# A change to a kernel

A Trainium2 kernel in Tile. Each change is traced through the code before it is run; then its result is given, and at the end why.

## The inputs

From the reference program:

~~~python
D_MODEL = 1024
BATCH = 1
SEQ = 1024
DEPTH = 1
CHUNK = 64
LEFT_CHUNKS = 8
BAND = (LEFT_CHUNKS + 1) * CHUNK
ATT_HEADS = 8
ATT_HEAD_DIM = 64
ATT_WIDTH = ATT_HEADS * ATT_HEAD_DIM
MAX_REL_DIST = 128
SGU_CHUNK = 128
SGU_GROUPS = 4
SGU_WIDTH = 512
SGU_GROUP_DIM = SGU_WIDTH // SGU_GROUPS
N_BRANCHES = 2
IN_WIDTH = 3 * ATT_WIDTH + 2 * SGU_WIDTH + N_BRANCHES * D_MODEL
D_FF = -(-(8 * D_MODEL) // (3 * 256)) * 256
EPS = 1e-6
_first_inputs = first_inputs
_narrow_inputs = first_inputs
D_PLE = 256
M_HEADS = 4
M_HEAD_DIM = 128
M_WIDTH = M_HEADS * M_HEAD_DIM
M_CONV = 5
M_CHUNK = 64
N_GATE = 4 * M_HEADS
A_HEADS = 8
A_KV_HEADS = 2
A_HEAD_DIM = 64
A_WIDTH = A_HEADS * A_HEAD_DIM
A_KV_WIDTH = A_KV_HEADS * A_HEAD_DIM
A_GROUP = A_HEADS // A_KV_HEADS
WINDOW = 128
A_BLOCK = 128
MIX_WIDTH = M_WIDTH + A_WIDTH
IN_WIDTH_2 = 4 * M_WIDTH + N_GATE + A_WIDTH + 2 * A_KV_WIDTH
D_FF_2 = ((-(-8 * D_MODEL // 3) + 255) // 256) * 256
ALPHA = (2 * DEPTH) ** 0.25
KW = 16
def setup_inputs(seed=0):
    out = dict(first_inputs(seed))
    for name, value in second_inputs(seed + 1).items():
        if name != "x":
            out[name + "_2"] = value
    for name, value in third_inputs(seed + 2).items():
        if name != "x":
            out[name + "_3"] = value
    return out
def setup_inputs(seed=0):
    import zlib
    import numpy as np
    out = dict(_drawn_inputs(seed))
    spreads = {}
    factors = {'conv_b_2': 35.832}
    for name, (base, spread) in spreads.items():
        noise = np.random.default_rng([zlib.crc32(name.encode()), seed]).standard_normal(out[name].shape)
        drawn = base * np.exp(spread * noise) if base else spread * noise
        out[name] = __import__('jax').numpy.asarray(drawn.astype(out[name].dtype))
    for name, factor in factors.items():
        out[name] = (out[name] * factor).astype(out[name].dtype)
    return out
~~~

## The kernel

This version passes the check below. Parts that the changes do not touch are left out, as marked.

~~~python
import math
from contextlib import ExitStack
import numpy as np
import concourse.bass as bass
import concourse.tile as tile
from concourse import mybir
from concourse._compat import with_exitstack
F32 = mybir.dt.float32
F32R = mybir.dt.float32r
AF = mybir.ActivationFunctionType
ALU = mybir.AluOpType
AX = mybir.AxisListType
PSUM = bass.MemoryType.PSUM
DRAM = bass.MemoryType.DRAM
P = 128
S = 1024
D = 1024
NT = S // P
KD = D // P
HS = S // 2
F_TILES = 2816 // P
LAST = 4
BIG = 1e30
EPS = 1e-6
@with_exitstack
def kernel_body(ctx: ExitStack, tc: tile.TileContext, a, out, blocks=(1, 2, 3)):
    nc = tc.nc
    mm = nc.tensor.matmul
    act = nc.scalar.activation
    stt = nc.vector.scalar_tensor_tensor
    tt = nc.vector.tensor_tensor
    ts = nc.vector.tensor_scalar
    def pool(name, bufs=1, space=None, side=None, c=ctx):
        kw = {} if space is None else {"space": space}
        if side:
            kw["side"] = side
        if space is not DRAM:
            kw["reuse_waits"] = "tile"
        return c.enter_context(tc.tile_pool(name=name, bufs=bufs, **kw))
    def f(ap):
        return ap.bitcast(F32)
    def row_bcast(src, n, off=0):
        return bass.AP(tensor=src.tensor, offset=src.offset + off, ap=[[0, P], [1, n]])
# ... lines 44 to 47 left out
    sq_c = const.tile([P, 4, P], F32, name="sq_c")
    nc.scalar.dma_start(sq_c, a["squares"])
    ident = sq_c[:, 0]
    mhalf = const.tile([P, 1], F32, name="mhalf")
    nc.vector.memset(mhalf, -0.5)
    eps_c = const.tile([P, 1], F32, name="eps_c")
    nc.vector.memset(eps_c, EPS)
    cols = const.tile([P, a["cols"].shape[1]], F32, name="cols")
    nc.scalar.dma_start(cols, a["cols"])
    COL = a["col_at"]
    half = const.tile([P, COL["halved"]], F32, name="half")
    nc.vector.tensor_scalar(out=half, in0=cols[:, 0:COL["halved"]], scalar1=0.5, scalar2=None, op0=ALU.mult)
    def col(name, i, src=None):
        o = COL[name] + i
        return (cols if src is None else src)[:, o:o + 1]
    def weight(src, pl=wp, bufs=4):
        raw = wp.tile([P, 1024], F32, name="w_raw", tag="w_raw", bufs=2)
        nc.sync.dma_start(raw, src)
        hi = pl.tile([P, 1024], F32R, name="w_hi", tag="w_hi", bufs=bufs)
        lo = pl.tile([P, 1024], F32R, name="w_lo", tag="w_lo", bufs=bufs)
        nc.vector.tensor_copy(hi, raw)
        nc.gpsimd.tensor_tensor(out=lo, in0=raw, in1=f(hi), op=ALU.subtract)
        return hi, lo
    def mm3(out_, terms, start=True, stop=True):
        n = len(terms)
        for i, ((lh, ll), (rh, rl)) in enumerate(terms):
            mm(out_, lh, rh, start=start and i == 0, stop=False)
            mm(out_, lh, rl, start=False, stop=False)
            mm(out_, ll, rh, start=False, stop=stop and i == n - 1)
    lane, turn = ["any"], [0]
    def mmtile(tag=None, bufs=2, shape=(P, 512)):
        if tag is None:
            tag = lane[0]
            if tag == "any":
                turn[0] += 1
                tag = ("mm", "mf", "mm")[turn[0] % 3]
            bufs = {"mm": 2, "mf": 1, "co": 3}[tag]
            if tag == "co":
                return pl_s[0].tile(list(shape), F32, name=tag, tag=tag, bufs=bufs)
        return ps.tile(list(shape), F32, name=tag, tag=tag, bufs=bufs)
    class on:
        def __init__(self, name):
            self.name = name
        def __enter__(self):
            self.old, lane[0] = lane[0], self.name
        def __exit__(self, *_):
            lane[0] = self.old
    def kslice(w, k, n=P):
        return tuple(t[:, k * n:(k + 1) * n] for t in w)
    def xslice(x, k, c0, c1):
        return tuple(t[:, k, c0:c1] for t in x)
    def fm(w, xh, nk=KD, k0=0, pt=None, start=True, stop=True):
        pt = mmtile() if pt is None else pt
        mm3(pt, [(kslice(w, k0 + k), xslice(xh, k, 0, HS)) for k in range(nk)], start, stop)
        return pt
    def split(hi, lo, src, scale=1.0, bias=None, eng=nc.vector):
        if bias is None:
            act(out=hi, in_=src, func=AF.Copy, scale=scale)
            if scale == 1.0:
                eng.tensor_tensor(out=lo, in0=src, in1=f(hi), op=ALU.subtract)
            else:
                stt(out=lo, in0=src, scalar=scale, in1=f(hi), op0=ALU.mult, op1=ALU.subtract)
        else:
            act(out=hi, in_=src, func=AF.Identity, bias=bias)
            stt(out=lo, in0=src, scalar=bias, in1=f(hi), op0=ALU.add, op1=ALU.subtract)
    def rstd_of(pl, ssum, n, eps, tag="rstd"):
        r = pl.tile([P, 1], F32, name=tag, tag=tag, bufs=4)
        ts(out=r, in0=ssum, scalar1=1.0 / n, scalar2=eps, op0=ALU.mult, op1=ALU.add)
        nc.gpsimd.tensor_tensor(out=r, in0=r, in1=mhalf, op=ALU.pow)
        return r
    def to_fm(xn, x_fm, t, nk=KD):
        hi, lo = x_fm[t // 4]
        c0 = (t % 4) * P
        for g in range(0, nk, 4):
            pt = mmtile("tr", 2)
            for j in range(4):
                nc.tensor.transpose(pt[:, j * P:(j + 1) * P], xn[:, (g + j) * P:(g + j + 1) * P], ident)
            pv = pt.rearrange("p (a b) -> p a b", a=4)
            split(hi[:, g:g + 4, c0:c0 + P], lo[:, g:g + 4, c0:c0 + P], pv)
    def rms_rows(pl, xt, gain, dst, tag="junk"):
        junk = pl.tile([P, D], F32, name="junk", tag=tag, bufs=1)
        ssum = pl.tile([P, 1], F32, name="ssum", tag="ssum", bufs=4)
        act(out=junk, in_=xt, func=AF.Square, accum_out=ssum)
        r = rstd_of(pl, ssum, D, EPS)
        stt(out=dst, in0=xt, scalar=r, in1=gain, op0=ALU.mult, op1=ALU.mult)
    class Staged:
        def __init__(self, *stages):
            self.stages, self.at, self.items = stages, 0, []
        def __call__(self, *item):
            if item:
                self.items.append(item)
            for k in range(len(self.stages) - 1, -1, -1):
                if 0 <= self.at - k < len(self.items):
                    self.stages[k](*self.items[self.at - k])
            self.at += 1
        def flush(self):
            for _ in self.stages[1:]:
                self()
    class FM:
        def __init__(self, parts):
            self.at = [(p_, j) for p_ in parts for j in range(p_.shape[1])]
        def __getitem__(self, idx):
            p_, k, c = idx
            if isinstance(k, slice):
                part, j = self.at[k.start]
                return part[p_, j:j + k.stop - k.start, c]
            part, j = self.at[k]
            return part[p_, j, c]
    def four(t):
        return t.rearrange("p (k c) -> p k c", c=HS)
    def fm_half(unit, tag):
        return tuple(FM([four(unit(f"{tag}{j}{g}")) for g in range(2)]) for j in range(2))
    def units(pl, n, tag="unit"):
        def unit(name):
            return pl.tile([P, 2048], F32R, name=name, tag=tag, bufs=n)
        return unit
    def same(dst, src, hf):
        return dst[:, hf * HS:(hf + 1) * HS], src
    def to_grid(dst, src, hf):
        d = dst.rearrange("p (c r) -> p c r", r=16)[:, :, 8 * hf:8 * hf + 8]
        return d, src.rearrange("p (r c) -> p c r", r=8)
    def same_rev(dst, src, hf):
        return dst[:, (1 - hf) * HS:(2 - hf) * HS], src[:, ::-1]
    def to_grid_rev(dst, src, hf):
        d, s = to_grid(dst, src, 1 - hf)
        return d, s[:, ::-1, ::-1]
    def heads_q(dst, src, hf, bias=None, view=same, eng=nc.vector):
        for h in range(2):
            o = 64 * h
            hi, sv = view(dst[o:o + 64, h], src[o:o + 64], hf)
            lo, _ = view(dst[64 - o:128 - o, h], src[o:o + 64], hf)
            split(hi, lo, sv, bias=None if bias is None else bias[o:o + 64], eng=eng)
    def heads_k(dst, dlo, src, hf, bias=None, view=same, dup=False):
        for h in range(2):
            o = 64 * h
            b = None if bias is None else bias[o:o + 64]
            hi, sv = view(dst[o:o + 64, h], src[o:o + 64], hf)
            if b is None:
                act(out=hi, in_=sv, func=AF.Copy)
            else:
                act(out=hi, in_=sv, func=AF.Identity, bias=b)
            other = view(dst[64 - o:128 - o, h], src[o:o + 64], hf)[0]
            if dup:
                nc.scalar.copy(other, hi)
            else:
                nc.gpsimd.tensor_copy(other, hi)
            for q in range(2) if dup else (h,):
                d, _ = view(dlo[64 * q:64 * q + 64, h] if dup else dlo[o:o + 64], src[o:o + 64], hf)
                if b is None:
                    tt(out=d, in0=sv, in1=f(hi), op=ALU.subtract)
                else:
                    stt(out=d, in0=sv, scalar=b, in1=f(hi), op0=ALU.add, op1=ALU.subtract)
    def heads_v(dst, vt, nb=NT):
        for g in range(0, nb, 4):
            pt = mmtile("tr", 2)
            for j in range(4):
                nc.tensor.transpose(pt[:, j * P:(j + 1) * P], vt[:, (g + j) * P:(g + j + 1) * P], ident)
            pv = pt.rearrange("p (b h d) -> p h b d", b=4, h=2)
            split(dst[:, :, g:g + 4, 0:64], dst[:, :, g:g + 4, 64:128], pv)
    def attend(*args, **kw):
        for _ in attend_steps(*args, **kw):
            pass
    def attend_steps(pl, qs, qh, ks, kl, vs, bias_of, blocks_of, dst_of, smax=640, sink=None,
               act_norm=False, deep=False, rev=False):
        extra = 1 if sink is not None else 0
        for u in range(NT // 2):
# ... lines 214 to 216 left out
            if not act_norm:
                pth, ptl = (pl.tile([P, nb, 2 * P], F32R, name=n, tag=n, bufs=1) for n in ("pth", "ptl"))
            else:
                pth, ptl = (wp.tile([P, nb, 2 * P], F32R, name=n, tag=n, bufs=4) for n in ("w_hi", "w_lo"))
            for z in range(2):
# ... lines 222 to 226 left out
                sp = pl_s[0].tile([P, np_, 512], F32, name="sp", tag="sp", bufs=(3 if deep else 2) if smax < 512 else 1)
# ... lines 228 to 234 left out
                st = pl.tile([P, smax + extra], F32, name="st", tag="st", bufs=3 if act_norm else 2)
                nmax = pl.tile([P, 1], F32, name="nmax", tag="nmax", bufs=4)
# ... lines 237 to 243 left out
                ssum = pl.tile([P, 1], F32, name="ssum", tag="ssum", bufs=4)
# ... lines 245 to 259 left out
            pv = mmtile("mm", 2)[:, :2 * P] if deep else pl_s[0].tile([P, 2 * P], F32, name="pv", tag="pv", bufs=1)
# ... lines 261 to 269 left out
            part = pl.tile([64, 2 * P], F32, name="part", tag="part", bufs=1)
# ... lines 271 to 278 left out
    def ffn(pl, x_fm, acc, w_in, w_out, before_last, done, group=2):
        pend = None
        def up(fi):
            at = tuple(pl.tile([P, S], F32R, name=f"act_{j}", tag=f"act_{j}", bufs=4) for j in ("hi", "lo"))
            wg, wu = weight(w_in[fi]), weight(w_in[F_TILES + fi])
            for hf in range(2):
                g = fm(wg, x_fm[hf])
                u = fm(wu, x_fm[hf])
                sg = pl.tile([P, HS], F32, name="sg", tag="sg", bufs=1)
# ... lines 288 to 293 left out
        def down(fis, ats, done=None):
            ws = [weight(w_out[fi]) for fi in fis]
            for t in range(NT):
                for n in range(2):
                    pt = mmtile()
                    mm3(pt, [(tuple(x[:, t * P:(t + 1) * P] for x in at), kslice(w, n, 512))
                             for at, w in zip(ats, ws)])
                    h = acc[t][:, n * 512:(n + 1) * 512]
                    tt(out=h, in0=h, in1=pt, op=ALU.add)
                if done:
                    done(t)
# ... lines 305 to 316 left out
    def tm(x_fm, t, ws, c0=0, n=512, nk=2, width=512, pt=None, start=True, stop=True, k0=0):
        pt = mmtile() if pt is None else pt
        hi, lo = x_fm[t // 4]
        r = slice((t % 4) * P, (t % 4 + 1) * P)
        terms = []
        for j, w in enumerate(ws):
            for k in range(nk):
                kk = k0 + j * nk + k
                terms.append(((hi[:, kk, r], lo[:, kk, r]),
                              tuple(x[:, k * width + c0:k * width + c0 + n] for x in w)))
        mm3(pt[:, :n], terms, start, stop)
        return pt
    def block1(x_src, begin, finish):
# ... lines 330 to 332 left out
        def new_fm(tag):
            return [fm_half(unit, f"{tag}{hf}") for hf in range(2)]
# ... lines 335 to 337 left out
        attT = rp.tile([P, 4, S], F32, name="attT")
        with ExitStack() as c:
            np1 = pool("norm1", c=c)
            gain = np1.tile([P, D], F32, name="gain")
            for t in range(NT):
                xt = np1.tile([P, D], F32, name="xt", tag="xt", bufs=4)
# ... lines 344 to 346 left out
                xn = np1.tile([P, D], F32, name="xn", tag="xn", bufs=2)
                rms_rows(np1, xt, gain, xn)
                to_fm(xn, x_fm, t)
        gates_d = dram.tile([16, P, S], F32, name="gates_d")
        with ExitStack() as c:
# ... lines 352 to 354 left out
            for hp in range(4):
# ... lines 356 to 359 left out
                kl = ap_.tile([P, S], F32R, name="kl", tag="kl", bufs=2)
                vt = ap_.tile([P, S], F32, name="vt", tag="vt", bufs=1)
# ... lines 362 to 368 left out
                for h in range(2):
                    hd = 2 * hp + h
                    bias = ap_.tile([P, 640], F32, name="bias", tag="bias", bufs=2)
# ... lines 372 to 375 left out
                    nc.vector.memset(bias[0:64, 0:64], -BIG)
                    def dst_of(u, src, hp=hp, h=h):
                        return attT[64 * h:64 * h + 64, hp, u * 256:(u + 1) * 256], src
                    attend(ap_, qs[:, h], qs[64 * h:64 * h + 64, h], ks[:, h], kl[64 * h:64 * h + 64],
                           vs[:, h], lambda t: bias[:, (4 - min(t, 4)) * P:],
                           lambda t: (max(0, t - 4), t + 1), dst_of, rev=True)
                for ci in ((0, 1, 2), (3, 4, 5, 6), (7, 8, 9, 10), (11, 12, 13, 14, 15))[hp]:
                    wg = weight(a["w_in"][16 + ci])
                    for hf in range(2):
                        with on("mf"):
                            pt = fm(wg, x_fm[hf])
                        go = ap_.tile([P, HS], F32, name="go", tag="go", bufs=2)
# ... lines 388 to 391 left out
        with ExitStack() as c:
            sp_ = pool("sgu", c=c)
            bs_b = sp_.tile([P, 512], F32, name="bs_b")
            nc.scalar.dma_start(bs_b, row_bcast(a["sgu_b"], 512))
            lg = sp_.tile([P, 512], F32, name="lg")
            nc.scalar.dma_start(lg, row_bcast(a["sgu_norm_gain"], 512))
            lb = sp_.tile([P, 512], F32, name="lb")
            nc.scalar.dma_start(lb, row_bcast(a["sgu_norm_bias"], 512))
            wsT = sp_.tile([P, 4, P], F32, name="wsT")
# ... lines 401 to 404 left out
            vln = sp_.tile([P, NT, 512], F32, name="vln")
            uT = sp_.tile([P, 4, S], F32, name="uT")
# ... lines 407 to 416 left out
            for g in range(4):
                for hf in range(2):
# ... lines 419 to 422 left out
                    mx = sp_.tile([P, 4, P], F32, name="mx", tag="mx", bufs=2)
# ... lines 424 to 429 left out
        with ExitStack() as c:
            bp = pool("br", c=c)
            att_u = [tuple(bp.tile([P, 4, HS], F32R, name=f"att{hf}{j}") for j in range(2)) for hf in range(2)]
# ... lines 433 to 437 left out
            for ci in range(8):
                w = weight(a["w_br"][ci])
                for hf in range(2):
                    gs = []
                    for b in range(2):
                        g = bp.tile([P, HS], F32, name="gt", tag="gt", bufs=4)
# ... lines 444 to 454 left out
        h = [hp_.tile([P, D], F32, name=f"h{t}") for t in range(NT)]
        h_fm = new_fm("h1")
        with ExitStack() as c:
            np1 = pool("norm2", c=c)
            gain = np1.tile([P, D], F32, name="gain")
# ... lines 460 to 463 left out
            def norm(t):
                xns[t] = np1.tile([P, D], F32, name="xn", tag="xn", bufs=2)
                rms_rows(np1, h[t], gain, xns[t])
# ... lines 467 to 477 left out
        def before_last():
            mo.close()
            nxt.append(begin())
            np1 = pool("norm3", c=mp)
            gain = np1.tile([P, D], F32, name="gain")
            nc.scalar.dma_start(gain, row_bcast(a["norm_final"], D))
            nxt.append((np1, gain))
# ... lines 485 to 491 left out
    def layer_norm(pl, src, dst, n, eps, g, b):
        nch = (n + 511) // 512
        st = pl.tile([P, nch, 6], F32, name="bn_st", tag="bn_st", bufs=3)
        for i in range(nch):
            nc.vector.bn_stats(out=st[:, i], in_=src[:, i * 512:(i + 1) * 512])
        mv = pl.tile([P, 2], F32, name="bn_mv", tag="bn_mv", bufs=4)
        nc.vector.bn_aggr(out=mv, in_=st)
        r = rstd_of(pl, mv[:, 1:2], 1, eps, "lrstd")
        ts(out=dst, in0=src, scalar1=mv[:, 0:1], scalar2=r, op0=ALU.subtract, op1=ALU.mult)
        if g is not None:
            tt(out=dst, in0=dst, in1=g, op=ALU.mult)
            (nc.gpsimd if n == D else nc.vector).tensor_tensor(out=dst, in0=dst, in1=b, op=ALU.add)
    ALPHA = 2.0 ** 0.25
    x2_d = dram.tile([S, D], F32, name="x2_d")
    def begin2():
        st = ExitStack()
        unit = units(pool("m2", c=st), 8)
        return st, [fm_half(unit, f"x2{hf}") for hf in range(2)]
    def finish1(t, ht, nxt, pl):
        nc.sync.dma_start(x2_d[t * P:(t + 1) * P], ht)
        to_fm(ht, nxt[1], t)
    mix_d = dram.tile([4, P, S], F32, name="mix_d")
    pj_d = [dram.tile([P, S], F32, name=f"pj_d{j}") for j in range(6)]
    pp_d = dram.tile([2, NT, P, HS], F32, name="pp_d")
    rows_d = dram.tile([2, 8, S], F32, name="rows_d")
    dec_d = dram.tile([8, 8], F32, name="dec_d")
    late = []
    def flush():
        while late:
            nc.sync.dma_start(*late.pop(0))
    def gqa(unit, unitb, h):
        with ExitStack() as c:
            gp = pool("gqa", c=c)
            pl_s[0] = pool("s2", space=PSUM, c=c)
            far = gp.tile([P, 384], F32, name="far")
            nc.scalar.dma_start(far, a["far"])
            sink = gp.tile([P, 8], F32, name="sink")
            nc.scalar.dma_start(sink, row_bcast(a["attn_sink_2"], 8))
            ts(out=sink, in0=sink, scalar1=-1.0, scalar2=None, op0=ALU.mult)
            def staged(src):
                r = wp.tile([P, S], F32, name="w_raw", tag="w_raw", bufs=2)
                nc.sync.dma_start(r, src)
                return r
            def halves(x):
                return [x[:, hf * HS:(hf + 1) * HS] for hf in range(2)]
# ... lines 537 to 542 left out
            def load_q(hp):
                qs = two(gp.tile([P, 2048], F32R, name="qs", tag="qs", bufs=1) if hp % 2 else unitb("qs"))
                for hf, v in enumerate(halves(staged(pj_d[2 + hp]))):
                    heads_q(qs, v, hf, eng=nc.gpsimd if hp else nc.vector)
                return qs
# ... lines 548 to 553 left out
            for hp in range(4):
                aT = gp.tile([P, S], F32, name="aT", tag="aT", bufs=2)
                for hh in range(2):
                    hd = 2 * hp + hh
                    kv = hd // 4
                    bias = gp.tile([P, 384], F32, name="bias", tag="bias", bufs=2)
                    nc.gpsimd.tensor_scalar(out=bias, in0=far, scalar1=-(2.0 ** (2 - hd)), scalar2=None, op0=ALU.mult)
                    def bias_of(t):
                        return bias[:, (P if t == 0 else 0):(256 if t == NT - 1 else 384)]
                    def dst_of(u, src, aT=aT, hh=hh):
                        return aT[64 * hh:64 * hh + 64, u * 256:(u + 1) * 256], src
                    attend(gp, qs[:, hh], qs[64 * hh:64 * hh + 64, hh], ks[:, kv], kl[64 * hh:64 * hh + 64, kv],
# ... lines 566 to 582 left out
    def ple_proj(pl):
        p = [weight(a["p_2"][k]) for k in range(2)]
        for n in range(2):
            w = weight(a["w_ple_proj_2"][n, 0])
            for t in range(NT):
                pt = mmtile()
                mm3(pt, [(kslice(x, t), kslice(w, k, 512)) for k, x in enumerate(p)])
                o = pl.tile([P, HS], F32, name="pj", tag="pj", bufs=2)
                act(out=o, in_=pt, func=AF.Copy)
                nc.scalar.dma_start(pp_d[n, t], o)
    def mlstm(x_fm):
        rs = ExitStack()
        lc = pool("mcols", side="right", c=rs)
        acols = lc.tile([P, NT, 2, 4], F32, name="acols")
        wacols = lc.tile([P, NT, 2, 4], F32, name="wacols")
        emcols = lc.tile([P, NT, 2, 4], F32, name="emcols")
        dec = lc.tile([P, 2, 4, NT], F32, name="dec")
        KS = 128.0 ** -0.5
        with ExitStack() as c:
            rp = pool("rows", c=c)
            def row(name):
                return rp.tile([64, S], F32, name=name)
# ... lines 605 to 620 left out
            def scan(o, d0, d1, op0, op1):
                sc = nc.vector.tensor_tensor_scan
                sc(out=o[0:4], data0=d0[0:4], data1=d1[0:4], initial=0.0, op0=op0, op1=op1)
                r = slice(None, None, -1)
                sc(out=o[32:36, r], data0=d0[32:36, r], data1=d1[32:36, r], initial=0.0, op0=op0, op1=op1)
# ... lines 626 to 631 left out
            mp_ = rp.tile([64, NT], F32, name="mp_")
            ml = rp.tile([64, NT], F32, name="ml")
# ... lines 634 to 638 left out
            nc.vector.tensor_copy(ml[32:64], M3[32:64, :, 0])
            def to_cols(dst, src):
                pt = mmtile("tr", 2)
                for ci in range(NT):
                    nc.tensor.transpose(pt[:, ci * 64:(ci + 1) * 64], src[:, ci * P:(ci + 1) * P], ident[0:64, 0:64])
                nc.vector.tensor_copy(dst, pt.rearrange("p (c d r) -> p c d r", c=NT, d=2)[:, :, :, 0:4])
            def bc(x):
                return x.unsqueeze(2).to_broadcast([64, NT, P])
# ... lines 647 to 668 left out
        for tag, n, bufs in (("xp", S + 4, 2), ("qk", S, 3), ("th", S, 1), ("kw0", S, 1), ("kw1", S, 1)):
            lp.tile([P, n], F32, name=tag, tag=tag, bufs=bufs)
        vt = lp.tile([P, NT, 4, V1], F32, name="vt")
# ... lines 672 to 677 left out
        for h in range(4):
            qk = []
            for j in (h, 4 + h):
                w = weight(a["w_in_2"][j])
                xp = lp.tile([P, S + 4], F32, name="xp", tag="xp", bufs=2)
# ... lines 683 to 686 left out
                y = lp.tile([P, S], F32, name="qk", tag="qk", bufs=3)
                th = lp.tile([P, S], F32, name="th", tag="th", bufs=1)
# ... lines 689 to 698 left out
            st = [lp.tile([P, NT, V1], F32, name=f"st{d}", tag=f"st{d}") for d in range(2)]
            W = [lp.tile([P, S], F32, name=f"W{d}", tag=f"W{d}") for d in range(2)]
            qw = [lp.tile([P, S], F32, name=f"qw{d}", tag=f"qw{d}") for d in range(2)]
            kw = [lp.tile([P, S], F32, name=f"kw{d}", tag=f"kw{d}") for d in range(2)]
            hm = lp.tile([P, NT, P], F32, name="hm", tag="hm", bufs=1)
# ... lines 704 to 743 left out
            for d in range(2):
                zero = 0 if d == 0 else NT - 1
                for c0 in range(0, NT, 3):
# ... lines 747 to 754 left out
                    dn = lp.tile([P, 3], F32, name="dn", tag="dn", bufs=4)
# ... lines 756 to 761 left out
                    else:
                        h2 = lp.tile([P, 3, P], F32, name="h2", tag="h2", bufs=1)
# ... lines 764 to 766 left out
            so = lp.tile([P, S], F32, name="so", tag="so", bufs=2)
# ... lines 768 to 772 left out
            mv = lp.tile([P, NT, 2], F32, name="mv", tag="mv")
            rs_ = lp.tile([P, NT], F32, name="rs_", tag="rs_")
            for ci in range(NT):
                bs = lp.tile([P, 6], F32, name="bs", tag="bs", bufs=2)
# ... lines 777 to 783 left out
            hT = lp.tile([P, S], F32, name="hT", tag="hT", bufs=2)
# ... lines 785 to 792 left out
            for j in ((0, 1), (2,), (3,), (4, 5))[h]:
                w = weight(a["w_in_2"][(12, 13, 8, 9, 10, 11)[j]])
                for hf in range(2):
                    pj = lp.tile([P, HS], F32, name="pj", tag="pj", bufs=2)
# ... lines 797 to 803 left out
    def load_fm(r, src, nk, eng=nc.vector):
        for k in range(nk):
            for hf in range(2):
                hi, lo = (x[:, k, 0:HS] for x in r[hf])
                nc.sync.dma_start(f(lo), src[k][:, hf * HS:(hf + 1) * HS])
                act(out=hi, in_=f(lo), func=AF.Copy)
                eng.tensor_tensor(out=lo, in0=f(lo), in1=f(hi), op=ALU.subtract)
    def block2(x2, begin, finish):
# ... lines 812 to 819 left out
        h = [hp_.tile([P, D], F32, name=f"h{t}") for t in range(NT)]
        mix = gqa(unit, unitb, h)
        x_fm = [fm_half(u, "y2") for u in (unitb, unit)]
        with ExitStack() as c:
            np_ = pool("ln1", c=c)
            g, b = (np_.tile([P, D], F32, name=n) for n in ("lng", "lnb"))
# ... lines 826 to 828 left out
            def rows(t):
                for n, ws in enumerate(wss):
                    pt = tm(mix, t, ws)
                    hh = h[t][:, n * 512:(n + 1) * 512]
                    tt(out=hh, in0=hh, in1=pt, op=ALU.add)
            def cols_of(t):
                to_fm(h[t], x_fm, t)
                act(out=h[t], in_=h[t], func=AF.Copy, scale=ALPHA)
# ... lines 837 to 841 left out
        def before_last():
            mo.close()
            nxt.append(begin())
            np_ = pool("ln2", c=hs)
            g, b = (np_.tile([P, D], F32, name=n) for n in ("lng", "lnb"))
            nc.scalar.dma_start(g, row_bcast(a["ln2_g_2"], D))
            nc.scalar.dma_start(b, row_bcast(a["ln2_b_2"], D))
            nxt.append((np_, g, b))
        with ExitStack() as c:
            pp = pool("ple", c=c)
            for n in range(2):
                ws = [weight(a["w_ple_gate_2"][n, j]) for j in range(4)]
                for t in range(NT):
                    pb = pp.tile([P, HS], F32, name="pb", tag="pb", bufs=4)
                    nc.sync.dma_start(pb, pp_d[n, t])
                    pa = tm(x_fm, t, ws)
                    sg = pp.tile([P, HS], F32, name="sg", tag="sg", bufs=2)
                    act(out=sg, in_=pa, func=AF.Sigmoid)
                    tt(out=sg, in0=sg, in1=pb, op=ALU.mult)
                    hh = h[t][:, n * 512:(n + 1) * 512]
                    nc.gpsimd.tensor_tensor(out=hh, in0=hh, in1=sg, op=ALU.add)
        done = Staged(lambda t: layer_norm(nxt[1][0], h[t], h[t], D, 1e-5, *nxt[1][1:]),
                      *(lambda t, fn=fn: fn(t, h[t], nxt[0], nxt[1][0]) for fn in finish))
# ... lines 865 to 869 left out
    x3_d = dram.tile([S, D], F32, name="x3_d")
    y_d = dram.tile([KD, P, S], F32, name="y_d")
    z_d = dram.tile([KD, P, S], F32, name="z_d")
    cv_d = dram.tile([4, P, S], F32, name="cv_d")
    rpb_d = dram.tile([8, 16, 31 * 16], F32, name="rpb_d")
    g3, xn3 = [None], {}
    def begin3():
        st = ExitStack()
        unit = units(pool("m4", c=st), 8)
        return st, [fm_half(unit, f"x3{hf}") for hf in range(2)]
    def finish2(t, ht, nxt, pl):
        if t == 0:
            g3[0] = pl.tile([P, D], F32, name="g3")
            nc.scalar.dma_start(g3[0], row_bcast(a["ln_g_3"], D))
        nc.sync.dma_start(x3_d[t * P:(t + 1) * P], ht)
        xn3[t] = pl.tile([P, D], F32, name="xn", tag="xn", bufs=3)
        rms_rows(pl, ht, g3[0], xn3[t])
    def finish2_fm(t, ht, nxt, pl):
        to_fm(xn3.pop(t), nxt[1], t)
    def group_norm_gate(pl, items, tag="sq"):
        rs, zs = [], []
        for v, hf, k, gain, dst in items:
            sq = pl.tile([P, HS], F32, name="sq", tag=tag, bufs=1)
            act(out=sq, in_=v, func=AF.Square)
            pt = mmtile()
            mm(pt, sq_c[:, 1], sq, start=True, stop=True)
            z = pl.tile([P, HS], F32, name="z", tag="z", bufs=2)
            nc.scalar.dma_start(z, z_d[k, :, hf * HS:(hf + 1) * HS])
            r = pl.tile([P, HS], F32, name="gr", tag="gr", bufs=2)
            nc.vector.tensor_copy(r, pt)
            rs.append(r)
            zs.append(z)
        for r in rs:
            act(out=r, in_=r, func=AF.Ln, scale=1.0 / 64, bias=eps_c)
        for r in rs:
            act(out=r, in_=r, func=AF.Exp, scale=-0.5)
        for z in zs:
            th = pl.tile([P, HS], F32, name="sq", tag=tag, bufs=1)
            act(out=th, in_=z, func=AF.Tanh, scale=0.5)
            stt(out=z, in0=th, scalar=1.0, in1=z, op0=ALU.add, op1=ALU.mult)
        for (v, hf, k, gain, dst), r, z in zip(items, rs, zs):
            stt(out=r, in0=v, scalar=gain, in1=r, op0=ALU.mult, op1=ALU.mult)
            if dst is None:
                nc.gpsimd.tensor_tensor(out=r, in0=r, in1=z, op=ALU.mult)
                nc.sync.dma_start(y_d[k, :, hf * HS:(hf + 1) * HS], r)
            else:
                tt(out=r, in0=r, in1=z, op=ALU.mult)
                split(dst[0], dst[1], r)
    def block3(x3, begin, finish):
        x_st, x_fm = x3
        w3 = a["w_in_3"]
        TAP, PAD = 31, 15
        POOL_TAPS = 10
# ... lines 923 to 926 left out
        nas, us = ExitStack(), ExitStack()
        np_ = pool("na", side="right", c=nas)
        pl_s[0] = pool("s3", space=PSUM, c=nas)
        mask = np_.tile([P, 768], F32, name="mask")
        nc.scalar.dma_start(mask, a["na_mask"])
        cp = pool("conv", side="right", c=us)
        def glu(i):
            wb, wa = weight(w3[4 + i]), weight(w3[i])
            u = cp.tile([P, S + 2 * PAD], F32, name="u", tag="u", bufs=2)
            nc.gpsimd.memset(u[:, 0:PAD], 0.0)
            nc.gpsimd.memset(u[:, S + PAD:], 0.0)
            for hf in range(2):
                sg = cp.tile([P, HS], F32, name="sg", tag="sg", bufs=1)
                act(out=sg, in_=fm(wb, x_fm[hf]), func=AF.Tanh, scale=0.5, bias=col("b_in_3", 4 + i, half))
                ts(out=sg, in0=sg, scalar1=1.0, scalar2=0.5, op0=ALU.add, op1=ALU.mult)
                stt(out=u[:, PAD + hf * HS:PAD + (hf + 1) * HS], in0=fm(wa, x_fm[hf]), scalar=col("b_in_3", i), in1=sg,
                    op0=ALU.add, op1=ALU.mult)
                yield 1
            return u
        def dwconv(i, u):
            y = cp.tile([P, S], F32, name="cy", tag="cy", bufs=2)
            y2 = cp.tile([P, S], F32, name="y2", tag="y2")
            for k in range(TAP):
# ... lines 950 to 957 left out
                else:
                    pr = cp.tile([P, S], F32, name="pr", tag="pr", bufs=1)
                    act(out=pr, in_=src, func=AF.Copy, scale=w)
                    nc.gpsimd.tensor_tensor(out=y2, in0=y2, in1=pr, op=ALU.add)
            tt(out=y, in0=y, in1=y2, op=ALU.add)
            nc.sync.dma_start(cv_d[i], y)
        def conv_ln(cp2, n_fm, hf):
            n_fm.extend(cp2.tile([P, 4, HS], F32R, name=f"cn{j}", tag=f"cn{j}") for j in range(2))
            for t in range(4):
                cv = cp2.tile([P, 4, P], F32, name="cv", tag="cv", bufs=2)
                c0 = (4 * hf + t) * P
                nc.scalar.dma_start(cv, cv_d[:, :, c0:c0 + P].rearrange("i p c -> p i c"))
                pt = mmtile()
                for i in range(4):
                    nc.tensor.transpose(pt[:, i * P:(i + 1) * P], cv[:, i], ident)
                xn = cp2.tile([P, 512], F32, name="xn", tag="xn", bufs=2)
                layer_norm(cp2, pt, xn, 512, EPS, None, None)
                pt = mmtile()
                for i in range(4):
                    nc.tensor.transpose(pt[:, i * P:(i + 1) * P], xn[:, i * P:(i + 1) * P], ident)
                sl = cp2.tile([P, 4, P], F32, name="sl", tag="sl", bufs=1)
                for i in range(4):
                    act(out=sl[:, i], in_=pt[:, i * P:(i + 1) * P], func=AF.Identity, scale=col("cln_g_3", i),
                        bias=col("cln_b_3", i))
                sl = sl.rearrange("p i c -> p (i c)")
                act(out=xn, in_=sl, func=AF.Tanh, scale=0.5)
                stt(out=sl, in0=xn, scalar=1.0, in1=sl, op0=ALU.add, op1=ALU.mult)
                hi, lo = (x[:, :, t * P:(t + 1) * P] for x in n_fm)
                split(hi, lo, sl.rearrange("p (i c) -> p i c", i=4), scale=0.5)
                yield 1
        def conv_pw(cp2, n_fm, hf):
            for i in range(0, 4, 2):
                wpw = weight(a["pw_w"][i // 2])
                items = []
                for j in range(2):
                    pv = fm(wpw, n_fm, nk=4, k0=4 * j)
                    v = cp2.tile([P, HS], F32, name="v", tag=("cv", "xn")[i // 2], bufs=2)
                    act(out=v, in_=pv, func=AF.Identity, bias=col("pw_b_3", i + j))
                    items.append((v, hf, i + j, col("gn_conv_g_3", i + j, half), None))
                    yield 1
                group_norm_gate(cp2, items, "sl")
        def zgate(pl, i):
            j = 8 + i if i < 4 else 20 + i
            wz = weight(w3[j])
            for hf in range(2):
                zr = pl.tile([P, HS], F32, name="zr", tag="zr", bufs=2)
                act(out=zr, in_=fm(wz, x_fm[hf]), func=AF.Identity, bias=col("b_in_3", j))
                nc.sync.dma_start(z_d[i, :, hf * HS:(hf + 1) * HS], zr)
                yield 1
        pend = []
        def na_pair(hp):
            wq, wk, wv = (weight(w3[j * 4 + hp]) for j in (3, 4, 5))
            qs = np_.tile([P, 2, S], F32R, name="qs", tag="qs", bufs=1)
            ks = np_.tile([P, 2, S], F32R, name="ks", tag="ks", bufs=1)
            kl = np_.tile([P, S], F32R, name="kl", tag="kl", bufs=1)
            vs = np_.tile([P, 2, NT, P], F32R, name="vs", tag="vs", bufs=1)
            vt = np_.tile([P, S], F32, name="vt", tag="vt", bufs=1)
            for hf in range(2):
                heads_q(qs, fm(wq, x_fm[hf]), hf, col("b_in_3", 12 + hp), to_grid_rev)
            for hf in range(2):
                heads_k(ks, kl, fm(wk, x_fm[hf]), hf, col("b_in_3", 16 + hp), to_grid)
            if pend:
                na_gate(*pend.pop(), None)
            for hf in range(2):
                d, sv = to_grid(vt, fm(wv, x_fm[hf]), hf)
                act(out=d, in_=sv, func=AF.Identity, bias=col("b_in_3", 20 + hp))
            heads_v(vs, vt)
            yield "in"
            aT = np_.tile([P, S], F32, name="aT", tag="vt", bufs=1)
            for h in range(2):
                hd = 2 * hp + h
                hk = np_.tile([P, 384], F32, name="hk", tag="hk", bufs=1)
                nc.scalar.dma_start(hk, bass.AP(tensor=rpb_d.tensor, offset=rpb_d.offset + hd * 16 * 496,
                                                ap=[[16, 8], [496, 16], [1, 384]]))
                bias = np_.tile([P, 768], F32, name="bias", tag="bias", bufs=1)
                for j in range(2):
                    sl = slice(384 * j, 384 * (j + 1))
                    stt(out=bias[:, sl], in0=hk, scalar=8.0, in1=mask[:, sl], op0=ALU.mult, op1=ALU.add)
                def bias_of(t):
                    o = 0 if t in (0, NT - 1) else 384
                    return bias[:, o + (P if t == 0 else 0):o + (256 if t == NT - 1 else 384)]
                def dst_of(u, src, aT=aT, h=h):
                    o = aT[64 * h:64 * h + 64].rearrange("p (r c) -> p c r", c=64)[:, 16 * u:16 * u + 16]
                    return o, src.rearrange("p (c r) -> p c r", r=16)
                yield from attend_steps(np_, qs[:, h], qs[64 * h:64 * h + 64, h], ks[:, h], kl[64 * h:64 * h + 64], vs[:, h],
                                        bias_of, lambda t: (max(0, t - 1), min(NT, t + 2)), dst_of, smax=384, rev=True)
            pend.append((hp, aT))
        def na_gate(hp, aT, last):
            group_norm_gate(np_, [(aT[:, hf * HS:(hf + 1) * HS], hf, 4 + hp, col("gn_att_g_3", hp, half),
                                   [x[:, 0] for x in last[hf]] if last else None) for hf in range(2)])
        def weave(main, *streams):
            left = [[st[0], [g for g, _ in st[1]], 0, sum(c for _, c in st[1]) / st[2]] for st in streams]
            def steps(st, upto):
                while st[1] and (upto is None or st[2] < upto):
                    with on(st[0]):
                        if next(st[1][0], None) is None:
                            st[1].pop(0)
                        else:
                            st[2] += 1
            for i, _ in enumerate(main):
                for st in left:
                    steps(st, st[3] * (i + 1))
            for st in left:
                steps(st, None)
        def conv_in(i):
            u = yield from glu(i)
            dwconv(i, u)
        lane[0] = "mm"
        for i in range(2):
            weave((), ("mf", [(conv_in(i), 2)], 1))
        p0 = na_pair(0)
        next(p0)
        weave(p0, ("mf", [(conv_in(2), 2), (conv_in(3), 2), (zgate(np_, 4), 2), (zgate(np_, 0), 2)], 8))
        us.close()
        with ExitStack() as c:
            cp2 = pool("conv2", side="right", c=c)
            n_fm = [[], []]
            p1 = na_pair(1)
            next(p1)
            weave(p1, ("mm", [(zgate(np_, i), 2) for i in (5, 1, 2, 3)] + [(conv_pw(cp2, n_fm[0], 0), 4)], 8),
                  ("mf", [(conv_ln(cp2, n_fm[0], 0), 4)], 5))
            p2 = na_pair(2)
            next(p2)
            weave(p2, ("mm", [(zgate(np_, i), 2) for i in (6, 7)] + [(conv_pw(cp2, n_fm[1], 1), 4)], 8),
                  ("mf", [(conv_ln(cp2, n_fm[1], 1), 4)], 4))
# ... lines 1083 to 1085 left out
        with ExitStack() as c:
            yp = pool("y3", c=c)
            unit = units(yp, 4)
            sev = [yp.tile([P, 3, HS], F32R, name="y3", tag="y3", bufs=4) for _ in range(4)]
            last = [[yp.tile([P, 1, HS], F32R, name="y7", tag="y7", bufs=4) for j in range(2)] for hf in range(2)]
            y_fm = [tuple(FM([four(unit("y3a")), sev[2 * hf + j], last[hf][j]]) for j in range(2)) for hf in range(2)]
            load_fm(y_fm, y_d, KD - 1)
            h = [yp.tile([P, D], F32, name=f"h{t}") for t in range(NT)]
            for t in range(NT):
                nc.scalar.dma_start(h[t], x3_d[t * P:(t + 1) * P])
            def w_out(t, n, ws, **kw):
                hh = h[t][:, n * 512:(n + 1) * 512]
                tt(out=hh, in0=hh, in1=tm(y_fm, t, ws, **kw), op=ALU.add)
            def known():
                for n in range(2):
                    ws = [weight(a["w_out_3"][n, j]) for j in range(3)]
                    for t in range(NT):
                        w_out(t, n, ws)
                        yield 1
            weave(p3, ("any", [(known(), 16)], 8))
            lane[0] = "any"
            na_gate(*pend.pop(), last)
            g = np_.tile([P, D], F32, name="fg", tag="qs", bufs=1)
            nc.scalar.dma_start(g, row_bcast(a["final_g_3"], D))
            ws = [weight(a["w_out_3"][n, 3]) for n in range(2)]
            for t in range(NT):
                for n in range(2):
                    w_out(t, n, ws[n:n + 1], k0=6)
                rms_rows(np_, h[t], g, h[t], "ks")
                finish[0](t, h[t])
        nas.close()
    def to_out(t, ht, *_):
        nc.sync.dma_start(out[t * P:(t + 1) * P], ht)
    def start(nxt, finish):
        with tc.tile_pool(name="xin", bufs=2) as pl:
            for t in range(NT):
                xt = pl.tile([P, D], F32, name="xt")
                nc.sync.dma_start(xt, a["x"][t * P:(t + 1) * P])
                for fn in finish:
                    fn(t, xt, nxt, pl)
        return nxt
# ... lines 1127 to 1136 left out
def _fm(w):
    k, n = w.shape
    return w.reshape(k // P, P, n // P, P).transpose(2, 1, 0, 3).reshape(n // P, P, k)
def _tm(w):
    k, n = w.shape
    return w.reshape(k // 256, 2, P, n // 512, 512).transpose(3, 0, 2, 1, 4).reshape(n // 512, k // 256, P, 1024)
def _colv(v):
    return v.reshape(-1, P).T
# ... lines 1145 to 1198 left out
    rs = np.clip(rr - 4, 0, 8)
# ... lines 1200 to 1212 left out
_NAMES = ["squares", "cols", "x", "norm_mix", "w_in", "w_vs", "rel", "sgu_norm_gain", "sgu_norm_bias", "sgu_wT", "sgu_b",
# ... lines 1214 to 1217 left out
def kernel(**inputs):
# ... lines 1219 to 1221 left out
    data, at = _layout(inputs)
    nc = _bacc.Bacc("TRN2", target_bir_lowering=False, num_devices=1)
    arrays, args = {}, {"col_at": at}
    for name in _NAMES:
        v = data[name]
        arrays[f"in_{name}_dram"] = v
        args[name] = nc.dram_tensor(f"in_{name}_dram", v.shape, mybir.dt.from_np(v.dtype), kind="ExternalInput").ap()
    out = nc.dram_tensor("out_0_dram", (S, D), F32, kind="ExternalOutput").ap()
# ... lines 1230 to 1234 left out
~~~

## The check

Each version is built for the chip and then run in the instruction-level simulator with its race detector on. The run must end, and the outputs must be finite and agree with the reference within bounds. A version can fail by a data race, a semaphore race, a deadlock, NaN or inf, wrong values, a read of memory that it has not written, or a refusal by the build. The simulator fills memory that was never written with NaN and refuses most reads of bytes that still belong to an earlier tile. Tile gives a tile its slot at its first write; tiles of one tag take their slots in the order in which the code first writes them, while other ready work may be reordered; a deadlock over slots is found when the kernel is built. The race detector takes semaphore waits and drains, with what follows from them, as order. Queue order serves between TensorE's matmuls and transposes, except in the row-tile case below; on another engine it does not order a compute instruction's write after an earlier compute instruction's read, whatever the distance. It also counts as data races, when nothing orders them, two engines on one PSUM bank and 32-partition quadrant, reads included; two matmuls from different row tiles of one tiling mode into one bank and quadrant; and two Pool instructions in which different Q7 cores both read or both write the same 16 partitions, the cores being counted from each operand's start partition. A wait on an engine's compute instruction covers its earlier compute instructions. Most reads of SBUF or PSUM bytes last written under another tensor's name are refused, padding included.

## Change 1, to the kernel above

~~~diff
--- before.py
+++ after.py
@@ -886,35 +886,30 @@
         rms_rows(pl, ht, g3[0], xn3[t])
     def finish2_fm(t, ht, nxt, pl):
         to_fm(xn3.pop(t), nxt[1], t)
-    def group_norm_gate(pl, items, tag="sq"):
-        rs, zs = [], []
-        for v, hf, k, gain, dst in items:
+    def group_norm_gate(pl, vs, gains, zd, yd, tag="sq"):
+        z = pl.tile([P, 2, HS], F32, name="z", tag="z", bufs=1)
+        nc.scalar.dma_start(z, zd)
+        r = pl.tile([P, 2, HS], F32, name="gr", tag="gr", bufs=1)
+        for i, v in enumerate(vs):
             sq = pl.tile([P, HS], F32, name="sq", tag=tag, bufs=1)
             act(out=sq, in_=v, func=AF.Square)
             pt = mmtile()
             mm(pt, sq_c[:, 1], sq, start=True, stop=True)
-            z = pl.tile([P, HS], F32, name="z", tag="z", bufs=2)
-            nc.scalar.dma_start(z, z_d[k, :, hf * HS:(hf + 1) * HS])
-            r = pl.tile([P, HS], F32, name="gr", tag="gr", bufs=2)
-            nc.vector.tensor_copy(r, pt)
-            rs.append(r)
-            zs.append(z)
-        for r in rs:
-            act(out=r, in_=r, func=AF.Ln, scale=1.0 / 64, bias=eps_c)
-        for r in rs:
-            act(out=r, in_=r, func=AF.Exp, scale=-0.5)
-        for z in zs:
+            nc.vector.tensor_copy(r[:, i], pt)
+        yield 1
+        act(out=r, in_=r, func=AF.Ln, scale=1.0 / 64, bias=eps_c)
+        act(out=r, in_=r, func=AF.Exp, scale=-0.5)
+        for i, v in enumerate(vs):
             th = pl.tile([P, HS], F32, name="sq", tag=tag, bufs=1)
-            act(out=th, in_=z, func=AF.Tanh, scale=0.5)
-            stt(out=z, in0=th, scalar=1.0, in1=z, op0=ALU.add, op1=ALU.mult)
-        for (v, hf, k, gain, dst), r, z in zip(items, rs, zs):
-            stt(out=r, in0=v, scalar=gain, in1=r, op0=ALU.mult, op1=ALU.mult)
-            if dst is None:
-                nc.gpsimd.tensor_tensor(out=r, in0=r, in1=z, op=ALU.mult)
-                nc.sync.dma_start(y_d[k, :, hf * HS:(hf + 1) * HS], r)
-            else:
-                tt(out=r, in0=r, in1=z, op=ALU.mult)
-                split(dst[0], dst[1], r)
+            act(out=th, in_=z[:, i], func=AF.Tanh, scale=0.5)
+            stt(out=z[:, i], in0=th, scalar=1.0, in1=z[:, i], op0=ALU.add, op1=ALU.mult)
+            stt(out=r[:, i], in0=v, scalar=gains[i], in1=r[:, i], op0=ALU.mult, op1=ALU.mult)
+        if yd is None:
+            tt(out=r, in0=r, in1=z, op=ALU.mult)
+        else:
+            nc.gpsimd.tensor_tensor(out=r, in0=r, in1=z, op=ALU.mult)
+            nc.sync.dma_start(yd, r)
+        return r
     def block3(x3, begin, finish):
         x_st, x_fm = x3
         w3 = a["w_in_3"]
@@ -986,16 +981,23 @@
                 split(hi, lo, sl.rearrange("p (i c) -> p i c", i=4), scale=0.5)
                 yield 1
         def conv_pw(cp2, n_fm, hf):
+            late = None
+            c = slice(hf * HS, (hf + 1) * HS)
             for i in range(0, 4, 2):
                 wpw = weight(a["pw_w"][i // 2])
-                items = []
+                vs = []
                 for j in range(2):
                     pv = fm(wpw, n_fm, nk=4, k0=4 * j)
                     v = cp2.tile([P, HS], F32, name="v", tag=("cv", "xn")[i // 2], bufs=2)
                     act(out=v, in_=pv, func=AF.Identity, bias=col("pw_b_3", i + j))
-                    items.append((v, hf, i + j, col("gn_conv_g_3", i + j, half), None))
+                    vs.append(v)
                     yield 1
-                group_norm_gate(cp2, items, "sl")
+                if late:
+                    yield from late
+                late = group_norm_gate(cp2, vs, [col("gn_conv_g_3", i + j, half) for j in range(2)],
+                                       z_d[i:i + 2, :, c].rearrange("k p c -> p k c"),
+                                       y_d[i:i + 2, :, c].rearrange("k p c -> p k c"), "sl")
+            yield from late
         def zgate(pl, i):
             j = 8 + i if i < 4 else 20 + i
             wz = weight(w3[j])
@@ -1017,7 +1019,8 @@
             for hf in range(2):
                 heads_k(ks, kl, fm(wk, x_fm[hf]), hf, col("b_in_3", 16 + hp), to_grid)
             if pend:
-                na_gate(*pend.pop(), None)
+                for _ in na_gate(*pend.pop()):
+                    pass
             for hf in range(2):
                 d, sv = to_grid(vt, fm(wv, x_fm[hf]), hf)
                 act(out=d, in_=sv, func=AF.Identity, bias=col("b_in_3", 20 + hp))
@@ -1042,9 +1045,14 @@
                 yield from attend_steps(np_, qs[:, h], qs[64 * h:64 * h + 64, h], ks[:, h], kl[64 * h:64 * h + 64], vs[:, h],
                                         bias_of, lambda t: (max(0, t - 1), min(NT, t + 2)), dst_of, smax=384, rev=True)
             pend.append((hp, aT))
-        def na_gate(hp, aT, last):
-            group_norm_gate(np_, [(aT[:, hf * HS:(hf + 1) * HS], hf, 4 + hp, col("gn_att_g_3", hp, half),
-                                   [x[:, 0] for x in last[hf]] if last else None) for hf in range(2)])
+        def na_gate(hp, aT, last=None):
+            r = yield from group_norm_gate(
+                np_, [aT[:, hf * HS:(hf + 1) * HS] for hf in range(2)], [col("gn_att_g_3", hp, half)] * 2,
+                z_d[4 + hp].rearrange("p (k c) -> p k c", k=2),
+                None if last else y_d[4 + hp].rearrange("p (k c) -> p k c", k=2))
+            if last:
+                for hf in range(2):
+                    split(last[hf][0][:, 0], last[hf][1][:, 0], r[:, hf])
         def weave(main, *streams):
             left = [[st[0], [g for g, _ in st[1]], 0, sum(c for _, c in st[1]) / st[2]] for st in streams]
             def steps(st, upto):
@@ -1074,11 +1082,11 @@
             n_fm = [[], []]
             p1 = na_pair(1)
             next(p1)
-            weave(p1, ("mm", [(zgate(np_, i), 2) for i in (5, 1, 2, 3)] + [(conv_pw(cp2, n_fm[0], 0), 4)], 8),
+            weave(p1, ("mm", [(zgate(np_, i), 2) for i in (5, 1, 2, 3)] + [(conv_pw(cp2, n_fm[0], 0), 6)], 8),
                   ("mf", [(conv_ln(cp2, n_fm[0], 0), 4)], 5))
             p2 = na_pair(2)
             next(p2)
-            weave(p2, ("mm", [(zgate(np_, i), 2) for i in (6, 7)] + [(conv_pw(cp2, n_fm[1], 1), 4)], 8),
+            weave(p2, ("mm", [(zgate(np_, i), 2) for i in (6, 7)] + [(conv_pw(cp2, n_fm[1], 1), 6)], 8),
                   ("mf", [(conv_ln(cp2, n_fm[1], 1), 4)], 4))
             p3 = na_pair(3)
             next(p3)
@@ -1104,7 +1112,8 @@
                         yield 1
             weave(p3, ("any", [(known(), 16)], 8))
             lane[0] = "any"
-            na_gate(*pend.pop(), last)
+            for _ in na_gate(*pend.pop(), last):
+                pass
             g = np_.tile([P, D], F32, name="fg", tag="qs", bufs=1)
             nc.scalar.dma_start(g, row_bcast(a["final_g_3"], D))
             ws = [weight(a["w_out_3"][n, 3]) for n in range(2)]
~~~

### Trace

1. Hunks in order.
   - `group_norm_gate` becomes a generator. `z` and `gr` change from two [P, 512] slots each to one [P, 2, 512] slot each. There is one load from `zd`, a `yield 1` after the PSUM copies, merged Ln and Exp, one multiply, and one store to `yd`. It returns `r`.
   - `conv_pw` collects `vs`, keeps a deferred gate `late`, and runs the first gate after the second pair of projections and the second gate after the loop. It touches `z_d[i:i+2]`, `y_d[i:i+2]` and the tags cv, xn, sl, z, gr.
   - `na_pair` drains `na_gate` with a for loop.
   - `na_gate` is a generator with `z_d[4+hp]` viewed as [P, 2, 512]. The last pair is split from `r[:, hf]`.
   - The `weave` counts for `conv_pw` go from 4 to 6 in the p1 and p2 calls.
   - The final `na_gate` is drained with a for loop.

2. Space in the pools. Old `z`: 2 × 2048 B; new: 1 × 4096 B per partition. `gr` is the same. No growth.

3. Is any generator created and never run? `late` from i=0 is run at i=2 by `yield from late`, and the second after the loop. Both `na_gate` callers iterate to the end. `r = yield from group_norm_gate(...)` receives the return value. Nothing is dropped.

4. Shapes and engines of the gate. `z_d[i:i+2, :, c].rearrange("k p c -> p k c")` is [P, 2, 512], with partitions outermost on the SBUF side. `z_d[4 + hp].rearrange("p (k c) -> p k c", k=2)` gives the same shape. The GpSimd multiply takes only SBUF operands. Both inputs are whole 128-partition tiles. `r[:, i]` is written for i=0 and 1 before the merged Ln reads all of `r`, and `z` is filled by the DMA. `mm` writes a fresh bank of [P, 512], which `tensor_copy` evacuates. These operands are legal and written.

5. Are the DRAM rows of `z_d` written first? Rows 0 and 4 come from the p0 weave; rows 5, 1, 2, 3 precede `conv_pw` in the p1 list; rows 6, 7 precede it in the p2 list. Each gate load is issued later in the code, and Tile supplies the waits. In order.

6. The gate order and numbers: gains `gn_conv_g_3` i+j match `vs[j]`; for attention the same gain is used for both halves. The algebra is unchanged: v·gain·rstd times (tanh+1)·z. The final split takes `r[:, hf]`, which matches `aT` half hf. Values hold.

7. How many yields does `conv_pw` give now? Two per i plus one inside each gate: i=0 gives 2, i=2 gives 2, the first gate 1, the second 1. That is 6, agreeing with the new constant.

8. The new constants alter the rate in `weave`: `sum(c for _, c in st[1]) / st[2]`. `conv_pw` consumes all of `n_fm`, which `conv_ln` produces in the other stream. In each main trip the "mm" stream is advanced before the "mf" stream. Is `conv_ln` still finished before `conv_pw` starts?
   p1: mm rate is (8+6)/8 = 1.75, mf rate is 4/5 = 0.8. Steps done after each trip:
   - i=0: mm limit 1.75, count 2; mf limit 0.8, count 1.
   - i=1: mm limit 3.5, count 4; mf limit 1.6, count 2.
   - i=2: mm limit 5.25, count 6; mf limit 2.4, count 3.
   - i=3: mm limit 7.0, count 7; mf limit 3.2, count 4.
   - i=4: mm limit 8.75, count 9.
   The four zgates use 8 counts, so the ninth, at i=4, is the first `conv_pw` step. `conv_ln` reached its fourth yield at i=3, after its t=3 `split`. p1 is in order.

9. p2: mm rate is (4+6)/8 = 1.25, exact in binary; mf rate is 4/4 = 1.
   - i=0: mm limit 1.25, count 2; mf count 1 (t=0).
   - i=1: mm limit 2.5, count 3; mf count 2 (t=1).
   - i=2: mm limit 3.75, count 4, so both zgates have made their last yields; mf count 3 (t=2).
   - i=3: mm limit 5.0, and 4 < 5.0 holds. `next` on zgate(7) returns None and pops it without counting. The next call enters `conv_pw(cp2, n_fm[1], 1)`. It executes `pv = fm(wpw, n_fm, nk=4, k0=4 * j)` for j=0, before the mf stream gets its fourth step.
   Old rate: (4+4)/8 = 1, limit 4 at i=3, 4 < 4 false, so `conv_pw` first ran at i=4, after t=3. The change moves the read across the write.

10. What does that matmul read? `xslice(x, k, 0, HS)` takes columns 0 to 511 of `cn0` and `cn1` for k=0..3. `conv_ln` has written `x[:, :, t * P:(t + 1) * P]` for t=0,1,2 only, that is columns 0 to 383. Columns 384 to 511 of the new tiles are written later in the code. `n_fm[1]` already holds two tiles, so no Python index error occurs.

11. Could anything put the t=3 write first? Tile builds its dependencies from code order, so the later `split` becomes a write after that read and waits for it. No schedule swaps them.

12. Whose bytes are columns 384 to 511? `cp2 = pool("conv2", ...)` has bufs=1, so tag cn0 has one slot, last used by the `n_fm[0]` tile in p1. The second `cn0` tile takes that slot with its t=0 write. The bytes past 383 still hold the hf=0 tile's data, which the check refuses to read.

13. Does this depend on hidden lines of `attend_steps`? The rates use only the printed constants. It needs at least four main trips. With fewer, the closing `steps(st, None)` would run the mm stream first, and `conv_pw` would still read before t=3. Only the trip number is hidden, not the order.

14. Could slots deadlock first around this point? Tag cv, bufs=2: order is cv(t=2), v(j=0), cv(t=3), v(j=1). v(j=0) is held to the deferred gate; cv(t=3) is released by its transposes, and v(j=1) takes that slot. The i=2 `v` tiles take xn slots after `conv_ln` is finished. The sl slot is free once t=3 has its split, and the first gate uses it later. z and gr have one slot, and the second gate's tiles follow the first gate's last read. No cycle.

15. Weighing: the gate's arithmetic, views and slots hold. The certain fault is the p2 weave: the first projection of hf=1 reads a quarter of the columns of `cn0` and `cn1` before they are written under those tiles. It is met on every schedule, and the expected refusal is of a read of another tile's leftover bytes, ahead of any comparison of values.

Verdict before the run: it reads memory that it has not written, or goes out of bounds (chance of passing: 4 in 100).

### Result

The version read memory that it had not written, or went out of bounds.

~~~text
RuntimeError: Attempt to read data for sbuf tensor cn0_23306 (id: 2468) accessed memory that's potentially conflicting with
  - cn0_22213 (line 960, id: 2303)
~~~

## Trying a fix

Steps 9 and 12 found this: `cn0_23306` is the hf=1 tile being read, and `cn0_22213` (line 960) the hf=0 tile whose bytes remain. The last `conv_ln` step must precede trip i=3, where the new count 6 starts `conv_pw`; p1 already satisfies this.

~~~diff
--- before.py
+++ after.py
@@ -1088,5 +1088,5 @@
             next(p2)
             weave(p2, ("mm", [(zgate(np_, i), 2) for i in (6, 7)] + [(conv_pw(cp2, n_fm[1], 1), 6)], 8),
-                  ("mf", [(conv_ln(cp2, n_fm[1], 1), 4)], 4))
+                  ("mf", [(conv_ln(cp2, n_fm[1], 1), 4)], 3))
             p3 = na_pair(3)
             next(p3)
~~~

With divisor 3 the mf limits are 1.33, 2.67 and 4.0, so `conv_ln` counts 2, 3 and 4 and its last `split` falls in trip i=2. The mm stream stands at 4 there, and `conv_pw` enters at i=3 with all 512 columns written. No tile or slot grows. The cv, xn and sl uses of `conv_ln` keep their order among themselves, and cv(t=3) now comes before v(j=0). The remaining risk is a fault in the deferred gates or the final split that the early stop hid. Chance of passing: 90 in 100.

The patched version passed the check.

The pass bears out the new rate: `conv_ln` finishes one trip before `conv_pw` enters (not run on a chip). It cures the fault, keeps the deferred gates and the count 6, and gives up only the spread of `conv_ln` over four trips. The "must precede trip i=3" is too strong: within that trip it would also do if the mf stream were listed first. In p1 the last `conv_ln` step falls in trip i=3 itself, so "p1 already satisfies this" is not literally true; `conv_pw` enters there only at i=4, so nothing needs mending. The fix needs at least three main trips, a count that rests on the left-out lines of `attend_steps`: with fewer, the closing `steps(st, None)` would run the mm stream first and `conv_pw` would again read before t=3. The pass shows that there were enough.

## Why change 1 failed

`weave` advances its streams in argument order within a trip, and Tile takes its dependencies from the code order that results. So bytes have to be written earlier in that order than they are read; the first projection reads all 512 columns, so here the last write of `conv_ln` has to come before it. The rule that refuses leftover bytes is the stated check's. Before the change the mm limit at i=3 was 4.0 against a count of 4, so `conv_pw` waited until i=4.

A chip would be harmed (not run): by code order the matmul precedes the write, so it would take stale columns as operand and give wrong values.

The trace in hindsight. The forecast was right. Step 9 decided it with the trip counts, and steps 10 and 12 turned them into the refused read. Recounted, step 8's p1 counts (7 and 4 at i=3, the ninth mm step at i=4) also hold. Step 13 leaned on the left-out `attend_steps` for the trip count and said so; the failure shows that the read was reached. Step 14's slot doubt is settled for the build, since a program was produced. The gate views and arithmetic of steps 4 and 6 stand unaltered in the patched version, which passed with them.

To carry over. When a step count or rate of interleaved generators changes, recount both streams trip by trip, in argument order, and check that each read of the consumer comes after the producer's writes of the bytes that it reads. Do it for every call, since p1 held here and p2 did not.
